# A change to a kernel

A Trainium2 kernel in Tile for eight cores. Each change is traced through the code before it is run; then its result is given, and at the end why.

## The inputs

From the reference program:

~~~python
D_MODEL = 1024
BATCH = 1
SEQ = 256
DEPTH = 1
CTX_LEN = 256
GRID_W = 64
D_RNN = 1024
RNN_HEADS = 4
RNN_HEAD_DIM = D_RNN // RNN_HEADS
CONV_W = 4
LRU_C = 8.0
D_POOL = 1024
POOL_WINDOWS = (2, 4, 8, 16)
POOL_GROUP = D_POOL // len(POOL_WINDOWS)
IN_COLS = 2 * D_RNN + D_POOL + 2 * D_MODEL
N_EXPERTS = 32
TOP_K = 4
D_FF = 1024
SWIGLU_LIMIT = 7.0
SWIGLU_ALPHA = 1.702
EPS = 1e-6
kernel_name = 'hybrid_rglru_pool_moe_block'
_drawn_inputs = setup_float32
def setup_float32(seed: int = 0) -> dict:
    key = jax.random.key(0)
    ks = iter(jax.random.split(key, 40))
    f32 = jnp.float32
    L = DEPTH
    def nrm(shape, scale):
        return jax.random.normal(next(ks), shape, f32) * scale
    def gain(shape):
        return 1.0 + 0.05 * jax.random.normal(next(ks), shape, f32)
    u = jax.random.uniform(next(ks), (L, 2, D_RNN), f32, minval=0.9, maxval=0.999)
    a0 = u ** (1.0 / LRU_C)
    lam = jnp.log(a0) - jnp.log1p(-a0)
    return {
        'x': nrm((BATCH, SEQ, D_MODEL), 1.0),
        'c': nrm((BATCH, D_MODEL), 1.0),
        'ctx': nrm((BATCH, CTX_LEN, D_MODEL), 1.0),
        'c_ctx': nrm((D_MODEL,), 1.0),
        'w_mod': nrm((L, D_MODEL, 6 * D_MODEL), 0.5 * D_MODEL ** -0.5),
        'b_mod': nrm((L, 6 * D_MODEL), 0.02),
        'norm_pre_mix': gain((L, D_MODEL)),
        'norm_post_mix': gain((L, D_MODEL)),
        'norm_pre_ffn': gain((L, D_MODEL)),
        'norm_post_ffn': gain((L, D_MODEL)),
        'w_in': nrm((L, D_MODEL, IN_COLS), D_MODEL ** -0.5),
        'conv_w': nrm((L, CONV_W, D_RNN), CONV_W ** -0.5),
        'conv_b': nrm((L, D_RNN), 0.02),
        'lru_wa': nrm((L, 2, RNN_HEADS, RNN_HEAD_DIM, RNN_HEAD_DIM), RNN_HEAD_DIM ** -0.5),
        'lru_ba': nrm((L, 2, D_RNN), 0.02),
        'lru_wx': nrm((L, 2, RNN_HEADS, RNN_HEAD_DIM, RNN_HEAD_DIM), RNN_HEAD_DIM ** -0.5),
        'lru_bx': nrm((L, 2, D_RNN), 0.02),
        'lru_lambda': lam,
        'pool_w': nrm((L, len(POOL_WINDOWS), POOL_GROUP, POOL_GROUP), POOL_GROUP ** -0.5),
        'pool_scale': 1.0 + 0.1 * jax.random.normal(next(ks), (L, D_POOL), f32),
        'w_rnn_proj': nrm((L, D_RNN, D_MODEL), D_RNN ** -0.5),
        'w_pool_proj': nrm((L, D_POOL, D_MODEL), D_POOL ** -0.5),
        'w_out': nrm((L, D_MODEL, D_MODEL), D_MODEL ** -0.5),
        'router_w': nrm((L, D_MODEL, N_EXPERTS), D_MODEL ** -0.5),
        'router_b': nrm((L, N_EXPERTS), 0.01),
        'exp_w1': nrm((L, N_EXPERTS, D_MODEL, 2 * D_FF), D_MODEL ** -0.5),
        'exp_b1': nrm((L, N_EXPERTS, 2 * D_FF), 0.02),
        'exp_w2': nrm((L, N_EXPERTS, D_FF, D_MODEL), D_FF ** -0.5),
        'exp_b2': nrm((L, N_EXPERTS, D_MODEL), 0.02),
    }
def setup_float32(seed=0):
    import zlib
    import numpy as np
    out = dict(_drawn_inputs(seed))
    spreads = {}
    factors = {'norm_post_ffn': 4.13, 'lru_ba': 8.0, 'lru_bx': 8.0, 'exp_b1': 8.0, 'exp_b2': 8.0}
    for name, (base, spread) in spreads.items():
        noise = np.random.default_rng([zlib.crc32(name.encode()), seed]).standard_normal(out[name].shape)
        drawn = base * np.exp(spread * noise) if base else spread * noise
        out[name] = __import__('jax').numpy.asarray(drawn.astype(out[name].dtype))
    for name, factor in factors.items():
        out[name] = (out[name] * factor).astype(out[name].dtype)
    return out
def setup_inputs():
    return {k: jnp.asarray(v).astype(jnp.bfloat16) for k, v in setup_float32(0).items()}
~~~

## The kernel

This version passes the check below.

~~~python
import math
import concourse.bass as bass
import concourse.tile as tile
from concourse import mybir
F32 = mybir.dt.float32
BF = mybir.dt.bfloat16
ALU = mybir.AluOpType
ACT = mybir.ActivationFunctionType
ALL8 = (("core_a", "core_b", "hbm"))
PAIR = ("core_a", "core_b")
GROUPS = [list(range(8))]
C = 256
EPS = 1e-6
NW2 = 5
def input_shard_spec():
    return {
        "conv_w": (None, None, PAIR),
        "conv_b": (None, PAIR),
        "lru_wa": (None, None, PAIR, None, "hbm"),
        "lru_wx": (None, None, PAIR, None, "hbm"),
        "lru_ba": (None, None, ALL8),
        "lru_bx": (None, None, ALL8),
        "lru_lambda": (None, None, ALL8),
        "pool_w": (None, PAIR, None, "hbm"),
        "pool_scale": (None, ALL8),
        "w_rnn_proj": (None, None, ALL8),
        "w_pool_proj": (None, None, ALL8),
        "exp_w1": (None, ALL8, None, None),
        "exp_b1": (None, ALL8, None),
        "exp_w2": (None, ALL8, None, None),
        "exp_b2": (None, ALL8, None),
    }
def kernel(tc, ins, outs):
    import contextlib
    with contextlib.ExitStack() as st:
        _body(tc, ins, outs, st)
def _body(tc, ins, outs, st):
    nc = tc.nc
    V, S, G, T, SP = nc.vector, nc.scalar, nc.gpsimd, nc.tensor, nc.sync
    out = outs[0]
    pid_sp = nc.sync.partition_id()
    pid_v = nc.vector.partition_id()
    ET = mybir.EngineType
    st.enter_context(tc.manual_schedule(engines={ET.PE, ET.Activation, ET.DVE, ET.Pool, ET.SP}))
    pool = st.enter_context(tc.tile_pool(name="sb", bufs=1))
    wpool = st.enter_context(tc.tile_pool(name="wexp", bufs=8))
    pp = st.enter_context(tc.tile_pool(name="pp", bufs=8, space=bass.MemoryType.PSUM))
    def ps(shape, dt=F32):
        t = pp.tile([128, 512] if dt == F32 else [128, 1024], dt, tag="ps", name="ps")
        n = 1
        for s in shape[1:]:
            n *= s
        ap = t[: shape[0], :n]
        if len(shape) == 3:
            ap = ap.rearrange("p (a b) -> p a b", a=shape[1])
        elif len(shape) == 4:
            ap = ap.rearrange("p (a b c) -> p a b c", a=shape[1], b=shape[2])
        return ap
    phase_cm = tc.tile_pool(name="phA", bufs=1)
    phase = [phase_cm.__enter__()]
    def keep(name, shape, dt=F32):
        return pool.tile(shape, dt, name=name)
    def sb(name, shape, dt=F32, tag=None):
        return phase[0].tile(shape, dt, name=name, tag=tag or name)
    def ts(e, o, i, s1, s2=None, op0=ALU.mult, op1=None):
        if op1 is None:
            return e.tensor_scalar(out=o, in0=i, scalar1=s1, scalar2=None, op0=op0)
        return e.tensor_scalar(out=o, in0=i, scalar1=s1, scalar2=s2, op0=op0, op1=op1)
    def stt(o, i, s, j, op0, op1, accum=None, e=None):
        return (e or V).scalar_tensor_tensor(out=o, in0=i, scalar=s, in1=j, op0=op0, op1=op1, accum_out=accum)
    def tt(e, o, a, b, op):
        return e.tensor_tensor(out=o, in0=a, in1=b, op=op)
    def A(o, i, f, **kw):
        return S.activation(o, i, f, **kw)
    def bc(ap, n):
        return ap.unsqueeze(2).to_broadcast([ap.shape[0], ap.shape[1], n])
    def warm(n):
        p = ps([128, 512])
        for _ in range(n):
            T.matmul(p, onesb[:], wsrc[:], start=True, stop=True)
    def rows_of(src, dst):
        for c in range(4):
            V.tensor_copy(xz[:, 0, 2 * c:2 * c + 2, 32 * c:32 * c + 32], src[:, 2 * c:2 * c + 2])
        for c in range(4):
            tt(V, xz[:, 1, 2 * c:2 * c + 2, 32 * c:32 * c + 32], src[:, 2 * c:2 * c + 2],
               xz[:, 0, 2 * c:2 * c + 2, 32 * c:32 * c + 32], ALU.subtract)
        p = ps([128, 2, 128])
        for z in range(2):
            for c in range(4):
                for w in range(2):
                    T.matmul(p[:, z], xz[:, w, 2 * c + z], idb[:], start=c == 0 and w == 0, stop=c == 3 and w == 1)
        S.copy(dst[:], p.rearrange("p a b -> p (a b)"))
    xt = [sb("xt%d" % i, [128, 1024], BF) for i in range(4)]
    def load_x(i):
        src = ins["ctx"] if i < 2 else ins["x"]
        SP.dma_start(out=xt[i][:], in_=src[0, (i % 2) * 128:(i % 2) * 128 + 128, :])
    load_x(0)
    cvec = keep("cvec", [16, 128], BF)
    SP.dma_start(out=cvec[0:8, :], in_=ins["c"][0, :].rearrange("(k p) -> k p", p=128))
    SP.dma_start(out=cvec[8:16, :], in_=ins["c_ctx"][:].rearrange("(k p) -> k p", p=128))
    for i in range(1, 4):
        load_x(i)
    wm = ins["w_mod"][0].rearrange("(k p) n -> p k n", p=128)
    wmA = sb("wmA", [128, 8, 256], BF)
    SP.dma_start(out=wmA[:], in_=wm[:, :, bass.ds(pid_sp * 256, 256)])
    vec1 = keep("vec1", [56, 128], BF)
    vec2 = keep("vec2", [12, 128], BF)
    vec3 = keep("vec3", [5, 128], BF)
    vec4 = keep("vec4", [24, 128], BF)
    VR = {}
    def load_vec(nm, ap, n):
        v = 0 if nm in ("b_mod", "n_prem") else 3 if nm.startswith("n_") else 2 if nm in ("ba", "bx", "pscale") else 1
        row = sum(m for w, _, m in VR.values() if w == v)
        SP.dma_start(out=(vec1, vec2, vec3, vec4)[v][row:row + n, :], in_=ap)
        VR[nm] = (v, row, n)
    load_vec("b_mod", ins["b_mod"][0].rearrange("(k p) -> k p", p=128), 48)
    wi = ins["w_in"][0].rearrange("(k p) n -> p k n", p=128)
    pair = pid_sp // 2
    w_xr = sb("w_xr", [128, 8, 256], BF)
    SP.dma_start(out=w_xr[:], in_=wi[:, :, bass.ds(pair * 256, 256)])
    load_vec("n_prem", ins["norm_pre_mix"][0].rearrange("(k p) -> k p", p=128), 8)
    w_g = sb("w_g", [128, 3, 8, 128], BF)
    SP.dma_start(out=w_g[:, 0], in_=wi[:, :, bass.ds(pid_sp * 128 + 1024, 128)])
    load_vec("conv_w", ins["conv_w"][0].rearrange("a (k p) -> (a k) p", p=128), 8)
    w_lru = sb("w_lru", [128, 2, 2, 2, 128], BF)
    SP.dma_start(out=w_lru[:, 0], in_=ins["lru_wa"][0, :, 0].rearrange("d (j p) n -> p d j n", p=128))
    load_vec("lam", ins["lru_lambda"][0], 2)
    SP.dma_start(out=w_lru[:, 1], in_=ins["lru_wx"][0, :, 0].rearrange("d (j p) n -> p d j n", p=128))
    load_vec("conv_b", ins["conv_b"][0].rearrange("(k p) -> k p", p=128), 2)
    SP.dma_start(out=w_g[:, 1], in_=wi[:, :, bass.ds(pid_sp * 128 + 3072, 128)])
    load_vec("ba", ins["lru_ba"][0], 2)
    SP.dma_start(out=w_g[:, 2], in_=wi[:, :, bass.ds(pid_sp * 128 + 4096, 128)])
    load_vec("bx", ins["lru_bx"][0], 2)
    w_xp = sb("w_xp", [128, 8, 256], BF)
    SP.dma_start(out=w_xp[:], in_=wi[:, :, bass.ds(pair * 256 + 2048, 256)])
    load_vec("pscale", ins["pool_scale"][:, :], 1)
    w_grp = sb("w_grp", [128, 2, 128], BF)
    SP.dma_start(out=w_grp[:], in_=ins["pool_w"][0, 0].rearrange("(p j) n -> p j n", p=128))
    wmB = sb("wmB", [128, 8, 512], BF)
    for h in range(2):
        SP.dma_start(out=wmB[:, 4 * h:4 * h + 4], in_=wm[:, 4 * h:4 * h + 4, bass.ds(pid_sp * 512 + 2048, 512)])
    load_vec("n_postm", ins["norm_post_mix"][0].rearrange("(k p) -> k p", p=128), 8)
    w_pr = sb("w_pr", [128, 2, 8, 128], BF)
    SP.dma_start(out=w_pr[:, 1], in_=ins["w_pool_proj"][0].rearrange("(p k) n -> p k n", p=128))
    load_vec("n_pref", ins["norm_pre_ffn"][0].rearrange("(k p) -> k p", p=128), 8)
    SP.dma_start(out=w_pr[:, 0], in_=ins["w_rnn_proj"][0].rearrange("(p k) n -> p k n", p=128))
    load_vec("n_postf", ins["norm_post_ffn"][0].rearrange("(k p) -> k p", p=128), 8)
    xor = keep("xor", [32, 1024], BF)
    w_r = keep("w_r", [128, 8, 32], BF)
    b_r = keep("b_r", [1, 32], BF)
    w_o = sb("w_o", [128, 1024], BF)
    b1r = keep("b1r", [128, 128], BF)
    b2t = keep("b2t", [4, 1024], BF)
    SMALL = [(w_o[:], ins["w_out"][0, bass.ds(pid_sp * 128, 128), :]),
             (w_r[:], ins["router_w"][0].rearrange("(k p) n -> p k n", p=128)),
             (xor[0:16, :], ins["x"][0, bass.ds(pid_sp * 16, 16), :]),
             (xor[16:32, :], ins["x"][0, bass.ds(pid_sp * 16 + 128, 16), :]),
             (b_r[:], ins["router_b"][:, :]),
             (b1r[0:64, :], ins["exp_b1"][0].rearrange("e (k p) -> (e k) p", p=128)),
             (b2t[:], ins["exp_b2"][0])]
    SEQ = [("1", 0, q) for q in range(4)]
    for e in range(1, 4):
        SEQ += [("1", e, 0), ("1", e, 1), ("2", e - 1, 0), ("1", e, 2), ("2", e - 1, 1), ("1", e, 3)]
    SEQ[-2:] = [("1", 3, 3), ("2", 2, 1), ("2", 3, 0), ("2", 3, 1)]
    wt = {}
    last = []
    wpools = [wpool]
    state = {"next": 0, "used": 0}
    def load(dst, src, depth):
        ins_ = SP.dma_start(out=dst, in_=src)
        if len(last) >= depth:
            tc.add_manual_dep(ins_.ins, last[-depth].ins.name,
                              mybir.DependencyInfo(mybir.DependencyClass.Sync, mybir.DependencyReason.DATA), reason="queue depth")
        last.append(ins_)
        if SMALL:
            dst, src = SMALL.pop(0)
            SP.dma_start(out=dst, in_=src)
    def load_next(depth):
        i = state["next"]
        state["next"] += 1
        layer, e, q = SEQ[i]
        src_pool = wpools[0 if i % (8 + NW2) < 8 else 1]
        if layer == "1":
            t = src_pool.tile([128, 2, 8, 256], BF, tag="we", name="we")
            w1e = ins["exp_w1"][0, e].rearrange("(k p) n -> p k n", p=128)
            for g in range(2):
                for h in range(2):
                    load(t[:, g, 4 * h:4 * h + 4], w1e[:, 4 * h:4 * h + 4, g * 1024 + q * 256:g * 1024 + q * 256 + 256], depth)
        else:
            t = src_pool.tile([128, 8, 512], BF, tag="we", name="we")
            w2e = ins["exp_w2"][0, e].rearrange("(k p) n -> p k n", p=128)
            if (e, q) == (3, 1):
                t = t[:].rearrange("p k (c n) -> p (k c n)", c=2).rearrange("p (c k n) -> p c k n", c=2, k=8)
                for c in range(2):
                    for h in range(2):
                        load(t[:, c, 4 * h:4 * h + 4], w2e[:, 4 * h:4 * h + 4, 512 + 256 * c:768 + 256 * c], depth)
            else:
                for h in range(4):
                    load(t[:, 2 * h:2 * h + 2], w2e[:, 2 * h:2 * h + 2, q * 512:(q + 1) * 512], depth)
        wt[SEQ[i]] = t
    def used(n):
        state["used"] += n
        while state["next"] < min(24, state["used"] + 8 + NW2):
            load_next(8)
    for i in range(8):
        load_next(4)
    modA = keep("modA", [128, 8, 4])
    modB = keep("modB", [128, 8, 4])
    ypa = keep("ypa", [128, 8, 256], BF)
    yra = keep("yra", [128, 8, 256], BF)
    mo = keep("mo", [128, 8, 256], BF)
    vt = keep("vt", [128, 2, 1088], BF)
    ccm = tc.collective(replica_groups=GROUPS, shared_outs=[t[:] for t in (modA, modB, ypa, yra, mo, vt)], sems=6)
    cc = ccm.__enter__()
    def gather(k, dst, src, **kw):
        n = cc.remote_dma_broadcast_einops(dst, src, remote_sem=cc.sems[k], **kw)
        cc.wait_inc(cc.sems[k], n, acquire=[dst])
    S.preload_act_table_set("exp_and_others")
    idf = keep("idf", [128, 128])
    G.memset(idf[:], 0.0)
    G.affine_select(out=idf[:], in_=idf[:], compare_op=ALU.not_equal, fill=1.0, base=0,
                    pattern=[[-1, 128]], channel_multiplier=1)
    dpq = sb("dpq", [128, 128])
    G.iota(dpq[:], pattern=[[-1, 128]], base=0, channel_multiplier=1, allow_small_or_imprecise_dtypes=True)
    ql = sb("ql", [128, 2, 64])
    G.iota(ql[:], pattern=[[0, 2], [1, 64]], base=0, channel_multiplier=0, allow_small_or_imprecise_dtypes=True)
    idb = keep("idb", [128, 128], BF)
    G.tensor_copy(idb[:], idf[:])
    blk = sb("blk", [128, 2, 64])
    G.memset(blk[:], 1.0)
    G.affine_select(out=blk[:], in_=blk[:], compare_op=ALU.is_ge, fill=0.0, base=0,
                    pattern=[[-64, 2], [0, 64]], channel_multiplier=1)
    G.affine_select(out=blk[:], in_=blk[:], compare_op=ALU.is_ge, fill=0.0, base=63,
                    pattern=[[64, 2], [0, 64]], channel_multiplier=-1)
    pick = keep("pick", [128, 64], BF)
    G.memset(pick[:], 0.0)
    G.tensor_copy(pick[0:64, :], idf[0:64, 0:64])
    G.memset(pick[64:65, :], 1.0)
    xpad = sb("xpad", [128, 2, 2, 260], BF)
    G.memset(xpad[:], 0.0)
    tri = keep("tri", [128, 128], BF)
    G.memset(tri[:], 1.0)
    G.affine_select(out=tri[:], in_=tri[:], compare_op=ALU.is_gt, fill=0.0, base=0,
                    pattern=[[1, 128]], channel_multiplier=-1)
    iot = keep("iot", [128, C], BF)
    G.iota(iot[:], pattern=[[1, C]], base=0, channel_multiplier=0, allow_small_or_imprecise_dtypes=True)
    wtab = sb("wtab", [128, 4])
    for g in range(4):
        V.memset(wtab[:, g:g + 1], float(1 << g))
    epst = keep("epst", [128, 2])
    V.memset(epst[:, 0:1], EPS)
    V.memset(epst[:, 1:2], 4 * EPS)
    onesb = keep("onesb", [128, 128], BF)
    V.memset(onesb[:], 1.0)
    wsrc = keep("wsrc", [128, 512], BF)
    V.memset(wsrc[:], 0.0)
    V.memset(b1r[64:128, :], 0.0)
    V.memset(b1r[64:65, :], 1.0)
    onesf = keep("onesf", [1, 32])
    V.memset(onesf[:], 1.0)
    hw = sb("hw", [128, 1])
    V.tensor_copy(hw[:], wtab[:, bass.ds(pid_v // 2, 1)])
    cs = sb("cs", [16, 128])
    A(cs[:], cvec[:], ACT.Tanh, scale=0.5)
    S.preload_act_table_set("natural_log_exp_and_others")
    pm1 = sb("pm1", [128, 128])
    pm2 = sb("pm2", [128, 128])
    pmi = sb("pmi", [128, 128])
    blk_f = blk[:].rearrange("p a b -> p (a b)")
    ql_f = ql[:].rearrange("p a b -> p (a b)")
    pmh = sb("pmh", [128, 128], BF)
    pml = sb("pml", [128, 128], BF)
    def pool_matrix():
        tt(V, pm1[:], pm1[:], blk_f, ALU.mult)
        ts(V, pm2[:], ql_f, hw[:], 64.0, ALU.add, ALU.min)
        ts(V, pmi[:], ql_f, hw[:], 0.0, ALU.subtract, ALU.max)
        tt(V, pm2[:], pm2[:], pmi[:], ALU.subtract)
        V.reciprocal(pmi[:], pm2[:])
        tt(V, pm1[:], pm1[:], pmi[:], ALU.mult)
        tt(V, pm1[:], pm1[:], idf[:], ALU.subtract)
        V.tensor_copy(pmh[:], pm1[:])
        tt(V, pml[:], pm1[:], pmh[:], ALU.subtract)
    ts(V, pm1[:], dpq[:], hw[:], 0.0, ALU.add, ALU.is_ge)
    ts(V, pm2[:], dpq[:], hw[:], 0.0, ALU.subtract, ALU.is_lt)
    stt(cs[:], cs[:], 1.0, cvec[:], ALU.add, ALU.mult)
    tt(V, pm1[:], pm1[:], pm2[:], ALU.mult)
    warm(7)
    p = ps([128, 16])
    T.transpose(p, cs[:], idf[0:16, 0:16])
    cT = sb("cT", [128, 8, 2, 2], BF)
    csf = sb("csf", [128, 2, 8])
    ts(V, csf[:], p.rearrange("p (a k) -> p a k", a=2), 0.5)
    cs2 = csf[:].rearrange("p a k -> p k a")
    V.tensor_copy(cT[:, :, 0, :], cs2)
    tt(V, cT[:, :, 1, :], cs2, cT[:, :, 0, :], ALU.subtract)
    ssq = sb("ssq", [128, 4])
    junk = sb("junk", [128, 1024], BF)
    junk2 = sb("junk2", [128, 1024], BF)
    for i in range(4):
        if i % 2 == 0:
            A(junk[:], xt[i][:], ACT.Square, accum_out=ssq[:, i:i + 1])
        else:
            stt(junk2[:], xt[i][:], 1.0, xt[i][:], ALU.mult, ALU.mult, accum=ssq[:, i:i + 1])
    rs0 = sb("rs0", [128, 4])
    A(rs0[:], ssq[:], ACT.Ln, scale=1.0 / 1024, bias=epst[:, 0:1])
    A(rs0[:], rs0[:], ACT.Exp, scale=-0.5)
    warm(6)
    p = ps([128, 2, 2, 2])
    for j in range(2):
        for k in range(8):
            T.matmul(p[:, j].rearrange("p a b -> p (a b)"), wmA[:, k, j * 128:(j + 1) * 128],
                     cT[:, k].rearrange("p a b -> p (a b)"), start=k == 0, stop=k == 7)
    mA = sb("mA", [128, 2, 2])
    mAh = sb("mAh", [128, 2, 2])
    V.tensor_copy(mAh[:], p[:, :, 0, :])
    tt(V, mA[:], mAh[:], p[:, :, 1, :], ALU.add)
    warm(3)
    xn = []
    for i in range(4):
        t = sb("xn%d" % i, [128, 1024], BF)
        ts(V, t[:], xt[i][:], rs0[:, i:i + 1])
        xn.append(t)
    gather(0, modA[:], mA[:].rearrange("p a b -> p (a b)"), repeat="R p f -> S p R f")
    groups = ((0, 1), (2, 3), (4, 5), (6,), (7,))
    pus = {}
    for grp in groups:
        p = ps([128, len(grp), 4, 128], BF)
        for z, k in enumerate(grp):
            for i in range(4):
                T.transpose(p[:, z, i], xn[i][:, k * 128:(k + 1) * 128], idb[:])
            pus[k] = p[:, z]
        if grp[0] == 2:
            p = ps([128, 56], BF)
            T.transpose(p, vec1[:], idb[0:56, 0:56])
            par1 = keep("par1", [128, 56])
            V.tensor_copy(par1[:], p)
    p = ps([128, 12], BF)
    T.transpose(p, vec2[:], idb[0:12, 0:12])
    par2 = keep("par2", [128, 12])
    par3 = keep("par3", [128, 5])
    par4 = keep("par4", [128, 24])
    pars = (par1, par2, par3, par4)
    def PV(nm, i=None):
        v, r, n = VR[nm]
        return pars[v][:, r:r + n] if i is None else pars[v][:, r + i:r + i + 1]
    mAf = sb("mAf", [128, 16, 2])
    gA = sb("gA", [128, 8, 2])
    tt(V, mAf[:], modA[:].rearrange("p r (j b) -> p (r j) b", j=2), bc(PV("b_mod")[:, 0:16], 2), ALU.add)
    stt(gA[:], mAf[:, 8:16, :], 1.0, bc(PV("n_prem"), 2), ALU.add, ALU.mult)
    uT = sb("uT", [128, 8, 512], BF)
    pxr = [ps([128, 2, 256]) for _ in range(2)]
    for k in (0, 2, 1, 4, 3, 5, 6, 7):
        for h, mi in ((0, 1), (1, 0)):
            src = pus[k][:, 2 * h:2 * h + 2].rearrange("p a b -> p (a b)")
            dst = uT[:, k, h * 256:(h + 1) * 256]
            if k in (2, 3, 6):
                A(dst, src, ACT.Identity, bias=mAf[:, k, mi:mi + 1], scale=gA[:, k, mi:mi + 1])
            else:
                ts(V, dst, src, gA[:, k, mi:mi + 1], mAf[:, k, mi:mi + 1], ALU.mult, ALU.add)
    for n, k in enumerate((0, 2, 1, 4, 3, 5, 6, 7)):
        for j in range(2):
            T.matmul(pxr[j].rearrange("p a b -> p (a b)"), w_xr[:, k, j * 128:(j + 1) * 128], uT[:, k], start=n == 0, stop=n == 7)
    V.tensor_copy(par2[:], p)
    pool_matrix()
    kneg = sb("kneg", [128, 2])
    kpos = sb("kpos", [128, 2])
    t1 = sb("t1", [128, 2])
    t2 = sb("t2", [128, 2])
    A(t1[:], PV("lam"), ACT.Abs)
    A(t1[:], t1[:], ACT.Exp, scale=-1.0)
    A(t1[:], t1[:], ACT.Ln, bias=1.0)
    S.preload_act_table_set("exp_and_others")
    hb = sb("hb", [128, 4])
    dg = sb("dg", [128, 4, 2, 128], BF)
    for j in range(2):
        for i in range(4):
            ts(G, dg[:, i, j], idf[:], PV("conv_w", 2 * i + j), 1.0, ALU.mult, ALU.mult)
    V.tensor_copy(xpad[:, 0, :, 2:258], pxr[0])
    S.copy(xpad[:, 1, :, 2:258], pxr[1])
    ts(V, t2[:], PV("lam"), -1.0, 0.0, ALU.mult, ALU.max)
    tt(V, t1[:], t1[:], t2[:], ALU.add)
    ts(V, kneg[:], t1[:], -4.0)
    ts(V, kpos[:], t1[:], 4.0)
    p = ps([128, 5], BF)
    T.transpose(p, vec3[:], idb[0:5, 0:5])
    V.tensor_copy(par3[:], p)
    ts(V, hb[:, 0:2], PV("ba"), 0.5)
    ts(V, hb[:, 2:4], PV("bx"), 0.5)
    ul = uT[:, :, 256:512]
    def gate_mm(q):
        p = ps([128, 256])
        for k in range(8):
            T.matmul(p, w_g[:, q, k], ul[:, k], start=k == 0, stop=k == 7)
        return p
    pg = gate_mm(0)
    gh = sb("gh", [128, 256])
    S.copy(gh[:], pg)
    xc = sb("xc", [128, 2, 512], BF)
    for j in range(2):
        p = ps([128, 2, 256])
        for i in range(4):
            T.matmul(p, dg[:, i, j], xpad[:, j, :, i:i + 256], start=i == 0, stop=i == 3)
        pf = p.rearrange("p a b -> p (a b)")
        if j == 0:
            ts(V, xc[:, j], pf, PV("conv_b", j), None, ALU.add)
        else:
            A(xc[:, j], pf, ACT.Identity, bias=PV("conv_b", j))
    g2 = sb("g2", [128, 256])
    tt(G, g2[:], gh[:], gh[:], ALU.mult)
    ts(G, g2[:], g2[:], 0.044715, 1.0, ALU.mult, ALU.add)
    tt(G, g2[:], g2[:], gh[:], ALU.mult)
    ts(G, gh[:], gh[:], 0.5, 0.0, ALU.mult, ALU.add)
    eye16 = keep("eye16", [128, 16], BF)
    G.memset(eye16[:], 0.0)
    for r in range(8):
        G.affine_select(out=eye16[:], in_=eye16[:], compare_op=ALU.not_equal, fill=1.0,
                        base=-16 * r, pattern=[[-1, 16]], channel_multiplier=1)
    selz = keep("selz", [128, 2, 4, 128], BF)
    G.memset(selz[:], 0.0)
    same32 = keep("same32", [128, 128])
    G.memset(same32[:], 0.0)
    for b in range(-3, 4):
        G.affine_select(out=same32[:], in_=same32[:], compare_op=ALU.not_equal, fill=1.0,
                        base=32 * b, pattern=[[-1, 128]], channel_multiplier=1)
    for i in range(2):
        for c in range(4):
            G.tensor_copy(selz[:, i, c, 32 * c + 16 * i:32 * c + 16 * i + 16], eye16[:])
    xz = keep("xz", [128, 2, 8, 128], BF)
    G.memset(xz[:], 0.0)
    xo = sb("xo", [128, 512], BF)
    V.tensor_copy(xo[:], xc[:, bass.ds(pid_v % 2, 1), :].rearrange("p a b -> p (a b)"))
    gt3 = []
    def sig_gate(q):
        p = gate_mm(q)
        sg = sb("sg%d" % q, [128, 256])
        A(sg[:], p, ACT.Tanh, scale=0.5)
        gt3.append(sg)
    ga, gi, aa, a2, th = [], [], [], [], []
    def lru_mm(q, dr):
        gt = sb("ga%d" % dr, [128, 512], F32, tag="xt%d" % dr) if q == 0 else sb("gi%d" % dr, [128, 512], BF)
        p = ps([128, 512])
        for j in range(2):
            T.matmul(p, w_lru[:, q, dr, j], xc[:, j], start=j == 0, stop=j == 1)
        A(gt[:], p, ACT.Tanh, scale=0.5, bias=hb[:, 2 * q + dr:2 * q + dr + 1])
        (ga, gi)[q].append(gt)
    lru_mm(0, 0)
    lru_mm(0, 1)
    for dr in range(2):
        t = sb("aa%d" % dr, [128, 512], F32, tag="xt%d" % (2 + dr))
        A(t[:], ga[dr][:], ACT.Exp, scale=kneg[:, dr:dr + 1], bias=kneg[:, dr:dr + 1])
        aa.append(t)
        t = sb("th%d" % dr, [128, 512], F32, tag="xn%d" % dr)
        A(t[:], ga[dr][:], ACT.Tanh, scale=kpos[:, dr:dr + 1], bias=kpos[:, dr:dr + 1])
        th.append(t)
        t = sb("a2%d" % dr, [128, 512], F32, tag="xn%d" % (2 + dr))
        tt(V, t[:], aa[dr][:], aa[dr][:], ALU.mult)
        stt(t[:], t[:], 1.0, th[dr][:], ALU.add, ALU.mult)
        a2.append(t)
    for dr in range(2):
        lru_mm(1, dr)
        stt(gi[dr][:], gi[dr][:], 1.0, xo[:], ALU.add, ALU.mult)
    S.preload_act_table_set("sqrt_and_others")
    for dr in range(2):
        A(a2[dr][:], a2[dr][:], ACT.Sqrt, scale=0.25)
    S.preload_act_table_set("exp_and_others")
    A(g2[:], g2[:], ACT.Tanh, scale=0.7978845608028654)
    sig_gate(1)
    sig_gate(2)
    xpt = sb("xpt", [128, 2, 256], BF)
    pxp = ps([128, 2, 256])
    for i in range(2):
        for k in range(8):
            T.matmul(pxp[:, i], uT[:, k, 256 + i * 128:384 + i * 128], w_xp[:, k], start=k == 0, stop=k == 7)
    V.tensor_copy(xpt[:], pxp)
    pB = ps([128, 4, 2])
    for j in range(4):
        for k in range(8):
            T.matmul(pB[:, j], wmB[:, k, j * 128:(j + 1) * 128], cT[:, k, :, 0], start=k == 0, stop=k == 7)
    mB = sb("mB", [128, 4])
    mBh = sb("mBh", [128, 4])
    V.tensor_copy(mBh[:], pB[:, :, 0])
    tt(V, mB[:], mBh[:], pB[:, :, 1], ALU.add)
    gather(1, modB[:], mB[:], repeat="R p f -> S p R f")
    hst = []
    for dr in range(2):
        if dr:
            stt(gh[:], g2[:], 1.0, gh[:], ALU.add, ALU.mult)
        b_ = sb("bb%d" % dr, [128, 512], F32, tag="xt%d" % dr)
        tt(V, b_[:], a2[dr][:], gi[dr][:], ALU.mult)
        hs = sb("hs%d" % dr, [128, 512], F32, tag="xn%d" % dr)
        if dr == 0:
            V.tensor_tensor_scan(hs[:], aa[dr][:], b_[:], 0.0, ALU.mult, ALU.add)
        else:
            V.tensor_tensor_scan(hs[:, 0:256][:, ::-1], aa[dr][:, 0:256][:, ::-1], b_[:, 0:256][:, ::-1], 0.0, ALU.mult, ALU.add)
            V.tensor_tensor_scan(hs[:, 256:512][:, ::-1], aa[dr][:, 256:512][:, ::-1], b_[:, 256:512][:, ::-1], hs[:, 0:1], ALU.mult, ALU.add)
        hst.append(hs)
    yp = sb("yp", [128, 256], BF)
    dT = sb("dT", [128, 2, 256], BF)
    p = ps([128, 2, 256])
    for j in range(2):
        for i in range(2):
            o = p[:, j, i * 128:(i + 1) * 128]
            T.matmul(o, xpt[:, i, j:256:2], pmh[:], start=True, stop=False)
            T.matmul(o, xpt[:, i, j:256:2], pml[:], start=False, stop=True)
    S.copy(dT[:], p)
    p = ps([128, 256])
    for j in range(2):
        T.matmul(p, w_grp[:, j], dT[:, j], start=j == 0, stop=j == 1)
    A(yp[:], p, ACT.Copy, scale=PV("pscale"))
    gather(2, ypa[:], yp[:], repeat="R (a k) f -> S (R a) k f", sizes={"k": 8})
    S.preload_act_table_set("natural_log_exp_and_others")
    yr = sb("yr", [128, 256], BF)
    hsum = sb("hsum", [128, 256])
    tt(V, hsum[:], hst[0][:, 256:512], hst[1][:, 256:512], ALU.add)
    tt(V, yr[:], hsum[:], gh[:], ALU.mult)
    gather(3, yra[:], yr[:], repeat="R (a k) f -> S (R a) k f", sizes={"k": 8})
    warm(8)
    p = ps([128, 24], BF)
    T.transpose(p, vec4[:], idb[0:24, 0:24])
    V.tensor_copy(par4[:], p)
    mBf = keep("mBf", [128, 32])
    tt(V, mBf[:], modB[:].rearrange("p r j -> p (r j)"), PV("b_mod")[:, 16:48], ALU.add)
    g1c, sh2c, sc2c, g2c = (mBf[:, 8 * q:8 * q + 8] for q in range(4))
    G1 = keep("G1", [128, 8])
    tt(V, G1[:], g1c, PV("n_postm"), ALU.mult)
    G2 = keep("G2", [128, 8])
    stt(G2[:], sc2c, 1.0, PV("n_pref"), ALU.add, ALU.mult)
    G3 = keep("G3", [128, 8])
    tt(V, G3[:], g2c, PV("n_postf"), ALU.mult)
    G3b = sb("G3b", [128, 8, 32])
    V.tensor_copy(G3b[:], bc(G3[:], 32))
    wrf = keep("wrf", [128, 8, 32])
    wrs = keep("wrs", [128, 8, 32])
    V.tensor_copy(wrf[:], w_r[:])
    tt(V, wrs[:], wrf[:], bc(G2[:], 32), ALU.mult)
    brf = keep("brf", [1, 32])
    V.tensor_copy(brf[:], b_r[:])
    shb = sb("shb", [128, 8, 32])
    V.tensor_copy(shb[:], bc(sh2c, 32))
    p = ps([32, 32])
    for k in range(8):
        T.matmul(p, shb[:, k], wrf[:, k], start=k == 0, stop=False)
    T.matmul(p, onesf[:], brf[:], start=False, stop=True)
    loff = keep("loff", [32, 32])
    S.copy(loff[:], p)
    xoT = keep("xoT", [128, 8, 32])
    p = ps([128, 8, 32], BF)
    for k in range(8):
        T.transpose(p[:, k], xor[:, k * 128:(k + 1) * 128], idb[0:32, 0:32])
    S.copy(xoT[:], p)
    b1g = keep("b1g", [128, 4, 8])
    p = ps([128, 4, 16], BF)
    T.transpose(p.rearrange("p a b -> p (a b)"), b1r[0:64, :], idb[0:64, 0:64])
    ts(V, b1g[:], p[:, :, 0:8], 1.702)
    mg = sb("mg", [128, 256], BF)
    mt = []
    for q, yy in ((1, ypa), (0, yra)):
        p = ps([128, 256])
        for r in range(8):
            T.matmul(p, w_pr[:, q, r], yy[:, r], start=r == 0, stop=r == 7)
        m_ = sb("mt%d" % q, [128, 256])
        stt(m_[:], gt3[q][:], 1.0, p, ALU.add, ALU.mult)
        mt.append(m_)
    tt(V, mg[:], mt[0][:], mt[1][:], ALU.add)
    v3 = "p (i s q) -> p i s q"
    ms = sb("ms", [128, 8, 8, 2, 16], BF)
    for b in range(4):
        p = ps([128, 2, 256])
        for z in range(2):
            T.matmul(p[:, z], w_o[:, (2 * b + z) * 128:(2 * b + z + 1) * 128], mg[:], start=True, stop=True)
        for z in range(2):
            dst = ms[:, :, 2 * b + z].rearrange("p s i q -> p i s q")
            src = p[:, z].rearrange(v3, i=2, s=8)
            if b % 2 == 0:
                V.tensor_copy(dst, src)
            else:
                S.copy(dst, src)
    gather(4, mo[:], ms[:].rearrange("p s k i q -> p s (k i q)"), rearrange="R p S f -> S p R f")
    G3r = keep("G3r", [128, 256])
    rows_of(G3b, G3r)
    phase_cm.__exit__(None, None, None)
    wpools.append(st.enter_context(tc.tile_pool(name="wexp2", bufs=NW2, reuse_waits="tile")))
    phase[0] = st.enter_context(tc.tile_pool(name="phB", bufs=1, reuse_waits="tile"))
    for i in range(8, 8 + NW2):
        load_next(4)
    warm(6)
    x1T = keep("x1T", [128, 8, 32])
    gls = []
    for q in range(3):
        gls.append([sb("%s%d" % (nm, q), [128, C]) for nm in ("gl", "thm", "ln")[1:]])
        G.memset(gls[q][0][:], 0.0)
        G.memset(gls[q][1][:], 0.0)
    actT = [sb("actT%d" % q, [128, 8, C], BF) for q in range(2)]
    yTs = [sb("yT%d" % q, [128, 4, C], BF) for q in range(2)]
    ysb = [sb("ysb%d" % t, [128, 1024], BF) for t in range(2)]
    G.memset(ysb[1][:], 0.0)
    for q in range(2):
        G.memset(yTs[q][:], 0.0)
    pm = ps([128, 8, 32])
    for r in range(8):
        T.matmul(pm.rearrange("p a b -> p (a b)"), idb[:], mo[:, r], start=r == 0, stop=r == 7)
    sq1 = sb("sq1", [128, 8, 32], BF)
    A(sq1[:], pm, ACT.Square)
    p = ps([128, 32])
    for k in range(8):
        T.matmul(p, onesb[:], sq1[:, k], start=k == 0, stop=k == 7)
    warm(5)
    mgn = sb("mgn", [128, 8, 32])
    tt(V, mgn[:], pm, bc(G1[:], 32), ALU.mult)
    rs1 = sb("rs1", [128, 32])
    A(rs1[:], p, ACT.Ln, scale=1.0 / 1024, bias=epst[:, 1:2])
    A(rs1[:], rs1[:], ACT.Exp, scale=-0.5)
    tt(V, mgn[:], mgn[:], rs1[:].unsqueeze(1).to_broadcast([128, 8, 32]), ALU.mult)
    tt(V, x1T[:], mgn[:], xoT[:], ALU.add)
    sq2 = sb("sq2", [128, 8, 32], BF)
    A(sq2[:], x1T[:], ACT.Square)
    x1b = sb("x1b", [128, 8, 32], BF)
    V.tensor_copy(x1b[:], x1T[:])
    p2 = ps([32, 1])
    for k in range(8):
        T.matmul(p2, sq2[:, k], onesb[:, 0:1], start=k == 0, stop=k == 7)
    pl = ps([32, 32])
    for k in range(8):
        T.matmul(pl, x1T[:, k], wrs[:, k], start=k == 0, stop=k == 7)
    pv = [ps([32, 4, 128], BF) for _ in range(2)]
    for k in range(8):
        T.transpose(pv[k // 4][:, k % 4], x1b[:, k], idb[:])
    rs2 = sb("rs2", [32, 1])
    A(rs2[:], p2, ACT.Ln, scale=1.0 / 1024, bias=epst[0:32, 0:1])
    A(rs2[:], rs2[:], ACT.Exp, scale=-0.5)
    snd = sb("snd", [32, 1088], BF)
    pvf = [t.rearrange("p a b -> p (a b)") for t in pv]
    lg = sb("lg", [32, 32])
    stt(lg[:], pl, rs2[:], loff[:], ALU.mult, ALU.add)
    top8 = sb("top8", [32, 8])
    V.max(out=top8[:], in_=lg[:])
    ngm = sb("ngm", [32, 1])
    ts(V, ngm[:], top8[:, 0:1], -1.0)
    ex = sb("ex", [32, 32])
    A(ex[:], lg[:], ACT.Exp, bias=ngm[:])
    A(snd[:, 512:1024], pvf[1], ACT.Copy, scale=rs2[:])
    ts(V, snd[:, 0:512], pvf[0], rs2[:])
    exm = sb("exm", [32, 32])
    den = sb("den", [32, 1])
    stt(exm[:], lg[:], top8[:, 3:4], ex[:], ALU.is_ge, ALU.mult, accum=den[:])
    V.reciprocal(den[:], den[:])
    ts(V, snd[:, 1024:1056], exm[:], den[:])
    stt(snd[:, 1056:1088], exm[:], den[:], snd[:, 1024:1056], ALU.mult, ALU.subtract)
    gather(5, vt[:], snd[:], repeat="R (i q) f -> S (R q) i f", sizes={"i": 2})
    ccm.__exit__(None, None, None)
    S.preload_act_table_set("silu_and_others")
    x1r = sb("x1r", [128, 256])
    rows_of(x1T, x1r)
    warm(3)
    PIECES = ((0, 512), (512, 256), (768, 256))
    fr = [sb("fr%d" % j, [128, 2, n], BF) for j, (_, n) in enumerate(PIECES)]
    oall = sb("oall", [128, 2, 1024], BF)
    ccm = tc.collective(replica_groups=GROUPS, shared_outs=[t[:] for t in fr + [oall]], sems=7)
    cc2 = ccm.__enter__()
    def gather2(k, dst, src, **kw):
        n = cc2.remote_dma_broadcast_einops(dst, src, remote_sem=cc2.sems[k], **kw)
        cc2.wait_inc(cc2.sems[k], n, acquire=[dst])
    wloc = sb("wloc", [128, 2, 4])
    V.tensor_copy(wloc[:], vt[:, :, bass.ds(pid_v * 4 + 1024, 4)])
    mloc = sb("mloc", [128, 2, 4], BF)
    ts(V, mloc[:], wloc[:], 0.0, None, ALU.is_gt)
    pcn = ps([1, 4])
    for i in range(2):
        T.matmul(pcn, onesb[:, 0:1], mloc[:, i], start=i == 0, stop=i == 1)
    p = ps([128, 2, 4])
    T.matmul(p[:, 0], tri[:], mloc[:, 0], start=True, stop=True)
    T.matmul(p[:, 1], tri[:], mloc[:, 1], start=True, stop=False)
    T.matmul(p[:, 1], onesb[:], mloc[:, 0], start=False, stop=True)
    warm(3)
    slot = sb("slot", [128, 2, 4])
    ts(V, slot[:], mloc[:], -4096.0, 4096.0, ALU.mult, ALU.add)
    I32 = mybir.dt.int32
    cnti = sb("cnti", [1, 8], I32)
    ts(V, cnti[:, 0:4], pcn, 4.0, float(C), ALU.add, ALU.min)
    V.tensor_scalar(out=cnti[:, 0:4], in0=cnti[:, 0:4], scalar1=0x1FC, scalar2=None, op0=ALU.bitwise_and)
    tt(V, slot[:], slot[:], p, ALU.add)
    why = "the counts are clamped where they are computed"
    shp = {}
    KINDS = {0: [], 20: [], 4: [(C, 2)], 8: [], 12: [(128, 4)], 16: [(128, 2)]}
    def load_shapes(eng, engine, cols, kinds):
        _, vals = nc.values_load_multi_w_load_instructions(
            cnti[0:1, cols], engines=[engine], min_val=1, max_val=512, skip_runtime_bounds_check_because=why)
        es = [c % 4 for c in range(cols.start, cols.stop)]
        for kind in kinds:
            for e in es:
                shp[eng, kind + e] = eng.shape_register(kind + e)
            eng.move_shape([shp[eng, kind + e] for e in es], [[(0 if kind == 20 else 1, v)] + KINDS[kind] for v in vals])
    load_shapes(T, ET.PE, slice(0, 1), [0, 20])
    load_shapes(S, ET.Activation, slice(0, 1), [0])
    def dyn(ap, eng, j):
        return ap.shape_from_register(shp[eng, j])
    sel = sb("sel", [128, 2, 4, C], BF)
    def select(e):
        for i in range(2):
            ts(V if e < 2 else G, sel[:, i, e], iot[:], slot[:, i, e:e + 1], None, ALU.is_equal)
    select(0)
    ovf = sb("ovf", [1, 4])
    ts(V, ovf[:], pcn, 128.0, 127.0, ALU.is_gt, ALU.mult)
    ts(V, cnti[:, 4:8], ovf[:], 1.0, None, ALU.add)
    load_shapes(V, ET.DVE, slice(0, 1), [0])
    selws = [sb("selw%d" % q, [128, 2, C], BF) for q in range(2)]
    def combine_select(e):
        for i in range(2):
            ts(G, selws[e % 2][:, i], iot[:], slot[:, i, e:e + 1], whalf[:, i, e:e + 1], ALU.is_equal, ALU.mult)
    vgs = {}
    def dispatch(e, bs):
        if e not in vgs:
            vgs[e] = sb("vg", [128, 8, C], BF, tag="vg%d" % (e % 2))
        vg = vgs[e]
        for b in bs:
            p = ps([128, 2, C])
            for z in range(2):
                k = 2 * b + z
                for i in range(2):
                    T.matmul(dyn(p[:, z], T, e), vt[:, i, k * 128:(k + 1) * 128], dyn(sel[:, i, e], T, e), start=i == 0, stop=i == 1)
            for z in range(2):
                k = 2 * b + z
                if b % 2 == 0:
                    ts(V, dyn(vg[:, k], V, e), dyn(p[:, z], V, e), G2[:, k:k + 1], sh2c[:, k:k + 1], ALU.mult, ALU.add)
                else:
                    A(dyn(vg[:, k], S, e), dyn(p[:, z], S, e), ACT.Identity, bias=sh2c[:, k:k + 1], scale=G2[:, k:k + 1])
    dispatch(0, range(4))
    warm(4)
    select(1)
    wlo = sb("wlo", [128, 2, 4])
    V.tensor_copy(wlo[:], vt[:, :, bass.ds(pid_v * 4 + 1056, 4)])
    tt(V, wloc[:], wloc[:], wlo[:], ALU.add)
    whalf = sb("whalf", [128, 2, 4])
    ts(V, whalf[:], wloc[:], 1.0 / 1.702)
    pf4 = [[ps([128, 512]) for _ in range(2)] for _ in range(2)]
    pcT = sb("pcT", [128, 4, 2, 256], BF)
    combT = sb("combT", [4, 256], BF)
    def combine_matrix(e):
        p = ps([128, 2, 2, 128], BF)
        for t in range(2):
            for i in range(2):
                T.transpose(p[:, t, i], selws[e % 2][:, i, t * 128:(t + 1) * 128], idb[:])
        S.copy(pcT[:, e], p.rearrange("p t i b -> p t (i b)"))
    def combine_weights():
        p = ps([4, 2, 128])
        for i in range(2):
            T.transpose(p[:, i], wloc[:, i], idf[:])
        S.copy(combT[:], p.rearrange("p a b -> p (a b)"))
    def combine_start():
        for i in range(2):
            for h in range(2):
                T.matmul(pf4[i][h], combT[:, i * 128:(i + 1) * 128], b2t[:, 512 * h:512 * h + 512], start=True, stop=False, skip_group_check=True)
    acts = {}
    TOP = 11.914 / (1.0 + math.exp(-11.914))
    def layer1(e, q):
        acts[e] = actT[e % 2]
        w = wt["1", e, q]
        for z in range(2):
            u = 2 * q + z
            pz = ps([128, 2, C])
            for g in range(2):
                o = dyn(pz[:, g], T, e)
                for k in range(8):
                    T.matmul(o, w[:, g, k, z * 128:(z + 1) * 128], dyn(vgs[e][:, k], T, e), start=k == 0, stop=k == 7 and g == 0)
                if g:
                    T.matmul(o, b1r[:], pick[:, 16 * e + 8 + u:16 * e + 9 + u].to_broadcast([128, C]).shape_from_register(shp[T, 20 + e]), start=False, stop=True)
            thm, ln = gls[u % 3]
            A(dyn(thm[:], S, e), dyn(pz[:, 0], S, e), ACT.Silu, scale=1.702, bias=b1g[:, e, u:u + 1])
            ts(V, dyn(ln[:], V, e), dyn(pz[:, 1], V, e), -6.0, 8.0, ALU.max, ALU.min)
            pending.append((e, u))
            if len(pending) > 1:
                finish1()
        used(1)
    pending = []
    def finish1():
        e, u = pending.pop(0)
        thm, ln = gls[u % 3]
        stt(acts[e][:, u], thm[:], TOP, ln[:], ALU.min, ALU.mult)
    def w2cols(e, c):
        w = wt["2", e, c // 512]
        if (e, c // 512) == (3, 1):
            return w[:, c // 256 - 2, :, c % 256:c % 256 + 128]
        return w[:, :, c % 512:c % 512 + 128]
    def layer2_t(e, c0, n):
        for c in range(c0, c0 + n, 256):
            p = ps([128, 2, C])
            for z in range(2):
                w = w2cols(e, c + 128 * z)
                for k in range(8):
                    T.matmul(dyn(p[:, z], T, e), w[:, k], dyn(acts[e][:, k], T, e), start=k == 0, stop=k == 7)
            b = c % 512 // 128
            V.tensor_copy(dyn(yTs[c0 // 512][:, b:b + 2], V, 4 + e), dyn(p, V, 4 + e))
        if (c0 + n) % 512 == 0:
            used(1)
    def blocks(ap, n):
        return ap.rearrange("p (a b) -> p a b", a=n // 128)
    def layer2_rows(e, c0, n):
        r = 12 + e if n == 512 else 16 + e
        for t in range(2):
            p = ps([128, n // 128, 128], BF)
            for z in range(n // 128):
                o, src = p[:, z], yTs[c0 // 512][:, c0 % 512 // 128 + z, 128 * t:128 * t + 128]
                if t:
                    T.matmul(dyn(o, T, 8 + e), src, dyn(idb[:], T, 8 + e), is_transpose=True)
                else:
                    T.transpose(o, src, idb[:])
            dst = ysb[t][:, c0:c0 + n]
            if t:
                S.activation(dyn(blocks(dst, n), S, r), dyn(p, S, r), ACT.Copy)
            else:
                S.copy(dst, p.rearrange("p a b -> p (a b)"))
    def combine(e, c0, n):
        h = c0 // 512
        r = 12 + e if n == 512 else 16 + e
        for i in range(2):
            toks = slice(128 * i, 128 * i + 128)
            dst = pf4[i][h][:, c0 % 512:c0 % 512 + n]
            T.matmul(dst, pcT[:, e, 0, toks], ysb[0][:, c0:c0 + n], start=False, stop=False, skip_group_check=True)
            T.matmul(dyn(blocks(dst, n), T, r), pcT[:, e, 1, toks], dyn(blocks(ysb[1][:, c0:c0 + n], n), T, r),
                     start=False, stop=e == 3, skip_group_check=True)
    def send(j):
        c0, n = PIECES[j]
        fT = sb("fT%d" % j, [128, 2, n], BF)
        for i in range(2):
            src = pf4[i][c0 // 512][:, c0 % 512:c0 % 512 + n]
            if i == 0:
                V.tensor_copy(fT[:, i], src)
            else:
                S.copy(fT[:, i], src)
        gather2(j, fr[j][:].rearrange("p i f -> p (i f)"), fT[:].rearrange("p i f -> p (i f)"), rearrange="R (S q) f -> S (R q) f")
    combine_select(0)
    select(2)
    for q in range(4):
        layer1(0, q)
        if q == 0:
            for eng, engine in ((T, ET.PE), (S, ET.Activation), (V, ET.DVE)):
                load_shapes(eng, engine, slice(1, 4), [0, 20] if eng is T else [0])
        if q == 1:
            dispatch(1, (0, 1))
        if q == 2:
            dispatch(1, (2, 3))
            combine_weights()
            load_shapes(V, ET.DVE, slice(0, 4), [4])
            load_shapes(T, ET.PE, slice(4, 8), [8, 12])
            load_shapes(S, ET.Activation, slice(4, 8), [12])
    combine_start()
    for e in range(1, 4):
        layer1(e, 0)
        layer1(e, 1)
        layer2_t(e - 1, 0, 512)
        combine_matrix(e - 1)
        combine_select(e)
        if e == 1:
            select(3)
        layer1(e, 2)
        layer2_rows(e - 1, 0, 512)
        if e < 3:
            layer2_t(e - 1, 512, 512)
            combine(e - 1, 0, 512)
            dispatch(e + 1, (0, 1))
            layer1(e, 3)
            layer2_rows(e - 1, 512, 512)
            dispatch(e + 1, (2, 3))
            combine(e - 1, 512, 512)
        else:
            load_shapes(T, ET.PE, slice(7, 8), [16])
            load_shapes(S, ET.Activation, slice(7, 8), [16])
            combine(2, 0, 512)
            layer1(3, 3)
            combine_matrix(3)
            warm(2)
            layer2_t(2, 512, 512)
            layer2_rows(2, 512, 512)
            warm(2)
            combine(2, 512, 512)
    while pending:
        finish1()
    S.preload_act_table_set("natural_log_exp_and_others")
    warm(3)
    layer2_t(3, 0, 512)
    layer2_rows(3, 0, 512)
    layer2_t(3, 512, 256)
    combine(3, 0, 512)
    send(0)
    layer2_rows(3, 512, 256)
    layer2_t(3, 768, 256)
    combine(3, 512, 256)
    send(1)
    layer2_rows(3, 768, 256)
    combine(3, 768, 256)
    send(2)
    warm(2)
    pF = ps([128, 256])
    for c in range(4):
        j = max(c - 1, 0)
        for i in range(2):
            T.matmul(pF, selz[:, i, c], fr[j][:, i, 256 * c - PIECES[j][0]:256 * c - PIECES[j][0] + 256],
                     start=c == 0 and i == 0, stop=c == 3 and i == 1)
    junk = sb("junkf", [128, 256], BF)
    ss = sb("ss", [128, 1])
    A(junk[:], pF, ACT.Square, accum_out=ss[:])
    p = ps([128, 1])
    T.matmul(p, same32[:], ss[:], start=True, stop=True)
    fo = sb("fo", [128, 256])
    tt(V, fo[:], pF, G3r[:], ALU.mult)
    rs3 = sb("rs3", [128, 1])
    A(rs3[:], p, ACT.Ln, scale=1.0 / 1024, bias=epst[:, 0:1])
    A(rs3[:], rs3[:], ACT.Exp, scale=-0.5)
    oT = sb("oT", [128, 256], BF)
    stt(oT[:], fo[:], rs3[:], x1r[:], ALU.mult, ALU.add)
    for c in range(4):
        gather2(3 + c, oall[:, :, 256 * c:256 * c + 256], oT[32 * c:32 * c + 32, :], repeat="R (i q) f -> S (R q) i f", sizes={"i": 2})
    ccm.__exit__(None, None, None)
    for c in range(4):
        SP.dma_start(out=out[0].rearrange("(i p) d -> p i d", p=128)[:, :, 256 * c:256 * c + 256], in_=oall[:, :, 256 * c:256 * c + 256])
~~~

## The check

Each version is built for the chip and then run in the instruction-level simulator with its race detector on. The run must end, and the outputs must be finite and agree with the reference within bounds. A version can fail by a data race, a semaphore race, a deadlock, NaN or inf, wrong values, a read of memory that it has not written, or a refusal by the build. The simulator fills memory that was never written with NaN and refuses most reads of bytes that still belong to an earlier tile. Tile gives a tile its slot at its first write; tiles of one tag take their slots in the order in which the code first writes them, while other ready work may be reordered; a deadlock over slots is found when the kernel is built.

## Change 1, to the kernel above

~~~diff
--- before.py
+++ after.py
@@ -2,6 +2,7 @@
 import concourse.bass as bass
 import concourse.tile as tile
 from concourse import mybir
+from concourse.replica_groups import get_cc_xor_peer_info
 F32 = mybir.dt.float32
 BF = mybir.dt.bfloat16
 ALU = mybir.AluOpType
@@ -654,8 +655,8 @@
     warm(3)
     PIECES = ((0, 512), (512, 256), (768, 256))
     fr = [sb("fr%d" % j, [128, 2, n], BF) for j, (_, n) in enumerate(PIECES)]
-    oall = sb("oall", [128, 2, 1024], BF)
-    ccm = tc.collective(replica_groups=GROUPS, shared_outs=[t[:] for t in fr + [oall]], sems=7)
+    oall = sb("oall", [128, 8, 256], BF)
+    ccm = tc.collective(replica_groups=GROUPS, shared_outs=[t[:] for t in fr + [oall]], sems=4)
     cc2 = ccm.__enter__()
     def gather2(k, dst, src, **kw):
         n = cc2.remote_dma_broadcast_einops(dst, src, remote_sem=cc2.sems[k], **kw)
@@ -871,12 +872,11 @@
             warm(2)
             layer2_t(2, 512, 512)
             layer2_rows(2, 512, 512)
-            warm(2)
+            warm(3)
             combine(2, 512, 512)
     while pending:
         finish1()
     S.preload_act_table_set("natural_log_exp_and_others")
-    warm(3)
     layer2_t(3, 0, 512)
     layer2_rows(3, 0, 512)
     layer2_t(3, 512, 256)
@@ -908,8 +908,16 @@
     A(rs3[:], rs3[:], ACT.Exp, scale=-0.5)
     oT = sb("oT", [128, 256], BF)
     stt(oT[:], fo[:], rs3[:], x1r[:], ALU.mult, ALU.add)
+    for arm in tc.SwitchCoreId([ET.Pool], n=128):
+        rank = arm.logical % 8
+        to = get_cc_xor_peer_info(arm.logical, rank)
+        cc2.remote_dma(oall[:, rank], oT[:], remote_sem=cc2.sems[3], pid=to.peer_pid, routing_id=to.peer_routing_id,
+                       dma_engine_mask=to.peer_dma_mask)
+        if rank == 0:
+            n = sum(get_cc_xor_peer_info(arm.logical + r, r).peer_dma_mask.bit_count() for r in range(8))
+            cc2.wait_inc(cc2.sems[3], n, acquire=[oall[:]])
+    ccm.__exit__(None, None, None)
+    o5 = out[0].rearrange("(i r q) (c n) -> c i q r n", i=2, r=8, c=4)
     for c in range(4):
-        gather2(3 + c, oall[:, :, 256 * c:256 * c + 256], oT[32 * c:32 * c + 32, :], repeat="R (i q) f -> S (R q) i f", sizes={"i": 2})
-    ccm.__exit__(None, None, None)
-    for c in range(4):
-        SP.dma_start(out=out[0].rearrange("(i p) d -> p i d", p=128)[:, :, 256 * c:256 * c + 256], in_=oall[:, :, 256 * c:256 * c + 256])
+        for i in range(2):
+            SP.dma_start(out=o5[c, i], in_=oall[32 * c + 16 * i:32 * c + 16 * i + 16])
~~~

### Trace

**1. The hunks, in order.**
- The import adds `get_cc_xor_peer_info`.
- `oall` changes shape from `[128, 2, 1024]` to `[128, 8, 256]`, and the second collective takes `sems=4` in place of 7.
- After `layer2_rows(2, 512, 512)`, `warm(2)` becomes `warm(3)`. The `warm(3)` after the last table preload goes away. These touch one "ps" PSUM slot each.
- Four broadcasts of `oT[32 * c:32 * c + 32, :]` on semaphores 3 to 6 become one `cc2.remote_dma` per core on semaphore 3, inside `for arm in tc.SwitchCoreId([ET.Pool], n=128)`. A wait is issued only under `if rank == 0`.
- The four stores from `oall` become eight, with a new view `o5` of `out`.

**2. Space.** Old `oall`: 2 × 1024 × 2 = 4096 bytes per partition. New `oall`: 8 × 256 × 2 = 4096 bytes. The pool does not grow.

**3. Semaphore indices.** `send(j)` uses `gather2(j, ...)` with j = 0, 1, 2, and the new transfer uses `cc2.sems[3]`. The largest index is 3 and `sems=4` gives 0 to 3. No index runs past the end, and no earlier gather uses 3.

**4. The warm matmuls.** `warm(n)` takes one bank, reads `onesb` and `wsrc` (both memset early), and writes a result nobody reads. With `warm(3)` gone after `while pending: finish1()`, one allocation of tag "ps" disappears, so later "ps" tiles may shift to other slots. Four banks are held by `pf4`, allocated before layer 1, and the pool has eight. Could the shift create a cycle? Around the end, `layer2_t(3, 0, 512)` allocates two tiles, each drained by the `V.tensor_copy` into `yTs`, and `layer2_rows` allocates two, each drained by ScalarE. Each drain follows its matmuls in the code and depends on no later allocation. The `pf4` tiles keep their owners until `send`. No circular wait is formed.

**5. Who sends to whom.** `rank = arm.logical % 8` and `to = get_cc_xor_peer_info(arm.logical, rank)`. By its name and arguments the peer is the core at xor distance `rank`.
- Logical 0: rank 0, 0 xor 0 = 0, so it sends to itself, into `oall[:, 0]`.
- Logical 1: 1 xor 1 = 0, into `oall[:, 1]` of core 0.
- Logical 5: 5 xor 5 = 0, into `oall[:, 5]` of core 0.
- Logical 7: 7 xor 7 = 0, into `oall[:, 7]` of core 0.

For logical 8 to 15 the xor clears the low three bits, giving 8, the first core of the next group of eight. So each group's data meets at its rank 0, with eight disjoint 512-byte blocks per partition. No two writers overlap.

**6. The wait on rank 0.** `n = sum(get_cc_xor_peer_info(arm.logical + r, r).peer_dma_mask.bit_count() for r in range(8))`. For `arm.logical` = 0 the terms r = 0 to 7 are exactly the eight calls of step 5, and each sender passes that same mask as `dma_engine_mask`. The wait therefore asks for one increment per engine chosen, over all eight transfers. The Trainium skill's DMA page says that data has all landed only when the full count has arrived; a full sum of the masks has that form. One wait on the semaphore, all increments counted: no smaller threshold exists for different increments to meet. How `remote_dma` counts in detail is not printed.

**7. The layout of the stores on core 0.** Row p = 32c + 16i + q of `oT` holds token 16·rank + q of half i, columns 256c to 256c + 255: `selz[:, i, c, 32 * c + 16 * i:...]` and `same32` use that order for `pF`, `rows_of(x1T, x1r)` gives the residual the same one. `o5` indexes `out` by `"(i r q) (c n) -> c i q r n"`, so row = 128i + 16r + q and column = 256c + n. `o5[c, i]` is [16, 8, 256] as (q, r, n).
- c = 0, i = 0: partitions 0 to 15.
- c = 1, i = 1: 32 + 16 = 48 to 63.
- c = 3, i = 1: 96 + 16 = 112 to 127.

The source slice is [16, 8, 256], matching, with the partition in dim 0 only. Values on core 0 come out right, and the eight stores write disjoint places.

**8. What went with the removed gathers.** `gather2(3 + c, ...)` broadcast to every core and then ran `cc2.wait_inc(cc2.sems[k], n, acquire=[dst])` on every core. Before, each of the eight cores received all of `oall` and waited four times. Now seven cores receive nothing, by step 5, and wait for nothing, since `if rank == 0` is false for them.

**9. Are the stores also restricted to rank 0?** The loop `for c in range(4): for i in range(2): SP.dma_start(out=o5[c, i], in_=oall[...])` stands after the switch and after `ccm.__exit__`, at top level of `_body`. No arm encloses it, so all eight cores issue all eight stores.

**10. What do those stores read on core 1?** Search for any writer of `oall` on core 1: no memset, no local copy. The only writes are the `remote_dma` transfers, and core 1's own goes to core 0's memory. So `oall` on core 1 is unwritten in all 4096 bytes of each partition, and equally on cores 2 to 7. `oall` is a tile of "phB", opened after `phase_cm.__exit__`, with `reuse_waits="tile"`, so its addresses may lie over old phase A tiles. Either the bytes were never written, or they still hold another tile's contents.

**11. Does anything close that?** `shared_outs` names `oall` as a destination of the collective but puts no data there. The Tile program lists a write in the arms, which orders instructions, yet no bytes arrive on seven cores. The single open point is whether a simulator run examines those seven cores' stores, or whether only one core's `out` is compared; the printed code does not decide this. The check counts a read of unwritten memory as a failure whatever is compared afterwards.

**12. Source lifetime.** `oT` has no later writer, so a transfer still in flight while a sender leaves the collective reads stable bytes.

**13. Weighing.** Space, semaphore counts, layout and PSUM slots close. The remaining fault is certain on every schedule for cores 1 to 7: the output stores read `oall` that nothing filled. The refused read would come before any comparison; NaN in the output of those cores is the next form of the same fault. The forecast is a read of unwritten or stale memory, with a pass only if the stores of the cores other than rank 0 are not held to the rule.

Verdict before the run: it reads memory that it has not written, or goes out of bounds (chance of passing: 38 in 100).

### Result

The version read memory that it had not written, or went out of bounds.

~~~text
concourse.bass_interp.WorkerFailure: Worker process crashed during simulation: 2 (exit code 1), 3 (exit code 1), 4 (exit code 1), 5 (exit code 1), 6 (exit code 1), 7 (exit code 1), 8 (exit code 1)
Worker 2 raised RuntimeError: Attempt to read data for sbuf tensor oall_1031 (id: 172) accessed memory that's potentially conflicting with
- xc_480 (line 65, id: 90)
- g2_493 (line 65, id: 91)
- xo_559 (line 65, 
~~~

## Trying a fix

Steps 9 and 10 found it: the message names `oall_1031`, and the crashed workers 2 to 8 are likely cores 1 to 7, counted from one. The listed `xc_480`, `g2_493`, `xo_559` are phase A tiles under it. The stores need rank 0's guard.

~~~diff
--- before.py
+++ after.py
@@ -919,5 +919,7 @@
     ccm.__exit__(None, None, None)
     o5 = out[0].rearrange("(i r q) (c n) -> c i q r n", i=2, r=8, c=4)
-    for c in range(4):
-        for i in range(2):
-            SP.dma_start(out=o5[c, i], in_=oall[32 * c + 16 * i:32 * c + 16 * i + 16])
+    for arm in tc.SwitchCoreId([ET.SP], n=128):
+        if arm.logical % 8 == 0:
+            for c in range(4):
+                for i in range(2):
+                    SP.dma_start(out=o5[c, i], in_=oall[32 * c + 16 * i:32 * c + 16 * i + 16])
~~~

Only the core that receives the eight blocks now reads `oall`, after the announced count, so no core reads old phase A bytes. Two risks come with it: a second switch, now on SP, must order its arm after the Pool arms' count, and `out` stays unwritten on seven cores. If the check compares every core's `out`, that fails; the change itself supposes that it does not. A pass is somewhat more likely than not. Chance of passing: 64 in 100.

The patched version passed the check.

The run confirms that reads of `oall` on the cores that receive no data were the only fault the check sees. It passed with `out` unwritten on seven cores, so the check does not need their copies. The patch cures the fault and keeps the gather to one core. It does not restore the full output that every core stored before the change, which change 1 had already lost on seven cores. The patched version was not run on a chip, and no other place needs the guard.

## Why change 1 failed

The rule comes from the message and the stated check: most reads, these stores' among them, may not touch bytes that still belong to an earlier tile. In the first kernel `gather2(3 + c, ...)` with `repeat=` pushed to every receiver, and `acquire=[dst]` held that core's stores until the data was there. So stores outside any arm were right on all eight cores.

On a chip the seven cores would store stale bytes to `out`. Whether those copies are used is not printed, so harm stays open.

The trace in hindsight. Steps 9 and 10 decided it: no arm encloses the stores, and no writer of `oall` exists on seven cores.

Step 8 misplaces the waits: `cc.wait_inc` executes nothing by default, and later accesses of the `acquire=` buffers wait, which before the change were the four stores that read `oall`. Its "wait for nothing" is false too: the stores after the join wait for the largest count over the arms, and on seven cores the join's padding meets that count without data.

The first result settles step 11's doubt over the stores, since the other cores' stores are held to the rule, and step 10's either-or, since the bytes belonged to earlier tiles. The patched version's pass settles the rest of step 11: the check passes without any `out` from those cores.

Steps 5 and 6 rested on the name of `get_cc_xor_peer_info`, whose body is not printed; seven crashes agree with step 5, and the patched version keeps the same calls and the same count. Step 4 dates `pf4` too early: a tile gets its slot at its first write, which for `pf4` is in `combine_start()`, after the four `layer1(0, q)` calls; its conclusion does not change. No second fault showed.

To carry over. When a broadcast is replaced by a gather to one core, list on every other core who writes the receive buffer before each read that this core still makes.
